# A change to a kernel

A Trainium2 kernel in Tile for eight cores. Each change is traced through the code before it is run; then its result is given, and at the end why.

## The inputs

From the reference program:

~~~python
D_MODEL = 1024
BATCH = 1
SEQ = 256
DEPTH = 2
N_ATTN = (DEPTH + 1) // 2
N_LRU = DEPTH // 2
N_DENSE = (DEPTH + 1) // 2
N_MOE = DEPTH // 2
N_HEADS = 8
HEAD_DIM = D_MODEL // N_HEADS // 2
V_DIM = 2 * HEAD_DIM
Q_BLOCK = 128
SCALE = HEAD_DIM ** -0.5
NEG_INF = -1e30
NUM_BUCKETS = 32
MAX_EXACT = NUM_BUCKETS // 2
MAX_DISTANCE = 128
D_RNN = 1280
N_LRU_BLOCKS = 10
LRU_BLOCK = D_RNN // N_LRU_BLOCKS
CONV_WIDTH = 4
LRU_C = 8.0
D_FF = 2816
N_EXPERTS = 8
TOP_K = 2
D_FF_EXPERT = 3584
NORM_EPS = 1e-6
SUBLN_EPS = 1e-5
kernel_name = "hybrid_diffattn_rglru_moe"
~~~

The reference program's inputs, by name, type and shape, before any split over the cores:

~~~text
x: bfloat16 [1, 256, 1024]
norm_mix: bfloat16 [2, 1024]
norm_ffn: bfloat16 [2, 1024]
norm_final: bfloat16 [1024]
rel_bias: bfloat16 [32, 8]
attn_w_qkv: bfloat16 [1, 1024, 3072]
attn_w_o: bfloat16 [1, 1024, 1024]
attn_lambda_q1: bfloat16 [1, 64]
attn_lambda_k1: bfloat16 [1, 64]
attn_lambda_q2: bfloat16 [1, 64]
attn_lambda_k2: bfloat16 [1, 64]
attn_subln: bfloat16 [1, 128]
lru_w_in: bfloat16 [1, 1024, 2560]
lru_conv_w: bfloat16 [1, 4, 1280]
lru_conv_b: bfloat16 [1, 1280]
lru_gate_a_w: bfloat16 [1, 10, 128, 128]
lru_gate_a_b: bfloat16 [1, 1280]
lru_gate_x_w: bfloat16 [1, 10, 128, 128]
lru_gate_x_b: bfloat16 [1, 1280]
lru_lambda: bfloat16 [1, 1280]
lru_w_out: bfloat16 [1, 1280, 1024]
ffn_w_gate: bfloat16 [1, 1024, 2816]
ffn_w_up: bfloat16 [1, 1024, 2816]
ffn_w_down: bfloat16 [1, 2816, 1024]
moe_router: bfloat16 [1, 1024, 8]
moe_w_gate: bfloat16 [1, 8, 1024, 3584]
moe_w_up: bfloat16 [1, 8, 1024, 3584]
moe_w_down: bfloat16 [1, 8, 3584, 1024]
~~~

## The kernel

This version passes the check below. Parts that the changes do not touch are left out, as marked.

~~~python
import math
import ml_dtypes
import numpy as np
import concourse.bass as bass
from concourse import mybir
f32 = mybir.dt.float32
f16 = mybir.dt.float16
bf = mybir.dt.bfloat16
i32 = mybir.dt.int32
u32 = mybir.dt.uint32
AF = mybir.ActivationFunctionType
ALU = mybir.AluOpType
AX = mybir.AxisListType
ET = mybir.EngineType
ALL = [list(range(8))]
DEPTH = 3
W8 = ("core_a", "core_b", "hbm")
PAIR = ("core_a", "core_b")
AG = "R p f -> S p R f"
def input_shard_spec():
    return {
        "rel_bias": (None, W8),
# ... lines 23 to 34 left out
def _bucket_onehot():
    m = np.arange(384)
    n = 255 - m
    nn = np.maximum(n, 0)
    nf = np.maximum(nn, 1).astype(np.float32)
    large = 16 + (np.log(nf / np.float32(16)) / np.float32(math.log(8.0)) * np.float32(16)).astype(np.int32)
    large = np.minimum(large, 31)
    b = np.where(n < 0, 32, np.where(nn < 16, nn, large))
    oh = np.zeros((33, 384), ml_dtypes.bfloat16)
    oh[b, m] = 1.0
    return oh
def _gather(tc, pairs):
    with tc.collective(replica_groups=ALL, shared_outs=[e for e, _ in pairs], sems=len(pairs)) as cc:
        sems = cc.sems
        incs = [cc.remote_dma_broadcast_einops(e, m, remote_sem=s, repeat=AG) for (e, m), s in zip(pairs, sems)]
        for (e, _), s, i in zip(pairs, sems, incs):
            cc.wait_inc(s, i, acquire=[e])
class _Exchanges:
    def __init__(self, tc, outs):
        self.cm = tc.collective(replica_groups=ALL, shared_outs=outs, sems=len(outs))
        self.cc = self.cm.__enter__()
        self.sems = list(self.cc.sems)
    def send(self, pairs, **pattern):
        now = [(e, m, self.sems.pop(0)) for e, m in pairs]
        incs = [self.cc.remote_dma_broadcast_einops(e, m, remote_sem=s, **pattern) for e, m, s in now]
        for (e, _, s), i in zip(now, incs):
            self.cc.wait_inc(s, i, acquire=[e])
    def gather(self, pairs):
        self.send(pairs, repeat=AG)
    def alltoall(self, pairs):
        self.send(pairs, rearrange="R p S f -> S p R f")
    def close(self):
        self.cm.__exit__(None, None, None)
def _alltoall(tc, pairs):
    with tc.collective(replica_groups=ALL, shared_outs=[e for e, _ in pairs], sems=len(pairs)) as cc:
        sems = cc.sems
        incs = [cc.remote_dma_broadcast_einops(e, m, remote_sem=s, rearrange="R p S f -> S p R f") for (e, m), s in zip(pairs, sems)]
        for (e, _), s, i in zip(pairs, sems, incs):
            cc.wait_inc(s, i, acquire=[e])
def kernel(tc, ins, outs, tap=None):
    with tc.manual_schedule(engines={ET.PE, ET.Activation, ET.DVE, ET.SP, ET.Pool}):
        _body(tc, ins, outs, tap)
def _body(tc, ins, outs, tap):
    nc = tc.nc
    S, V, A, T, G = nc.sync, nc.vector, nc.scalar, nc.tensor, nc.gpsimd
    out = outs[0]
    def stt(o, i0, sc, i1, op0, op1, **k):
        return V.scalar_tensor_tensor(out=o, in0=i0, scalar=sc, in1=i1, op0=op0, op1=op1, **k)
    def dump(pool, ap, n):
        ob = pool.tile([128, n], bf, name="ob")
        V.tensor_copy(ob[:], ap)
        S.dma_start(out=out[0:128, 0:n], in_=ob[:])
    NT = [4 if l % 2 == 0 else 3 for l in range(8)]
    wgm, wum, wdm = {}, {}, {}
    DEP = mybir.DependencyInfo(mybir.DependencyClass.Sync, mybir.DependencyReason.DATA)
    issued = []
    def bulk(o, i, gate=None):
        d = S.dma_start(out=o, in_=i)
        if gate is not None:
            tc.add_manual_dep(d.ins, gate.ins.name, DEP, reason="behind an exchange")
        if len(issued) >= DEPTH:
            tc.add_manual_dep(d.ins, issued[-DEPTH].ins.name, DEP, reason="shallow queue")
        issued.append(d)
    pending = []
    def pump(n, gate=None):
        for j in range(min(n, len(pending))):
            bulk(*pending.pop(0), gate=gate if j < DEPTH else None)
    def load_expert(pool, l):
        e = par_s + l if l % 2 == 0 else l - par_s
        st = par_s * 3 if l % 2 == 0 else par_s * 4
        n = NT[l] * 128
        g = 0 if l == 7 else l
        wgm[l] = pool.tile([128, 8, n], bf, name="wgm%d" % l, tag="wgm%d" % g)
        wum[l] = pool.tile([128, 8, n], bf, name="wum%d" % l, tag="wum%d" % g)
        wdm[l] = pool.tile([128, NT[l], 1024], bf, name="wdm%d" % l, tag="wdm%d" % g)
        for w, nm in ((wgm, "moe_w_gate"), (wum, "moe_w_up")):
            src = ins[nm][0, bass.ds(e, 1), :, bass.ds(st * 128, n)].rearrange("e (k p) f -> p (e k) f", p=128)
            for q in range(2):
                pending.append((w[l][:, 4 * q:4 * q + 4, :], src[:, 4 * q:4 * q + 4, :]))
        src = ins["moe_w_down"][0, bass.ds(e, 1), bass.ds(st * 128, n), :].rearrange("e (k p) f -> p (e k) f", p=128)
        for q in range(0, NT[l], 2):
            w = min(2, NT[l] - q)
            pending.append((wdm[l][:, q:q + w, :], src[:, q:q + w, :]))
    with tc.sbuf_pool(name="keep", bufs=1) as keep, tc.psum_pool(name="jp", bufs=1) as jp:
        wz = keep.tile([128, 512], bf, name="wz")
        V.memset(wz[:], 0.0)
        jk = jp.tile([128, 512], f32, name="jk")
        def warm(n):
            for _ in range(n):
                T.matmul(jk[:], lhsT=wz[:, 0:128], rhs=wz[:], start=True, stop=True)
        NEARLY = 5
        with tc.sbuf_pool(name="pre", bufs=1) as pre:
            idf = keep.tile([128, 128], f32, name="idf")
            G.memset(idf[:], 1.0)
            G.affine_select(out=idf[:], in_=idf[:], pattern=[[-1, 128]], compare_op=ALU.is_equal, fill=0.0, base=0, channel_multiplier=1)
            rbv = pre.tile([33, 1], bf, name="rbv")
            V.memset(rbv[32:33, :], -1e30)
            onef = keep.tile([128, 128], f32, name="onef")
            V.memset(onef[:], 1.0)
            oneb = keep.tile([128, 128], bf, name="oneb")
            V.memset(oneb[:], 1.0)
            n05 = keep.tile([128, 2], f32, name="n05")
            V.memset(n05[:], -0.5)
            idb = keep.tile([128, 128], bf, name="idb")
            V.tensor_copy(idb[:], idf[:])
            idh = keep.tile([128, 128], f16, name="idh")
            V.tensor_copy(idh[:], idf[:])
            io = keep.tile([128, 512], f16, name="io")
            G.iota(io[:], pattern=[[1, 512]], base=0, channel_multiplier=0, allow_small_or_imprecise_dtypes=True)
            iof = keep.tile([128, 8], f32, name="iof")
            G.iota(iof[:], pattern=[[1, 8]], base=0, channel_multiplier=0, allow_small_or_imprecise_dtypes=True)
            tri = keep.tile([128, 128], bf, name="tri")
# ... lines 147 to 149 left out
            oh = pre.tile([33, 384], bf, name="oh")
            x_sb = keep.tile([128, 2, 1024], bf, name="x_sb", tag="x3all")
            rows0 = pre.tile([8, 128], bf, name="rows0")
# ... lines 153 to 163 left out
            wqkv = pre.tile([128, 8, 3, 128], bf, name="wqkv")
# ... lines 165 to 167 left out
            rows = pre.tile([20, 128], bf, name="rows")
            lam4 = pre.tile([1, 4, 64], bf, name="lam4")
# ... lines 170 to 174 left out
            cols0 = pre.tile([128, 8], f32, name="cols0")
            cols = keep.tile([128, 20], f32, name="cols")
            x1T = pre.tile([128, 256], f32, name="x1T")
            x2T = pre.tile([128, 256], f32, name="x2T")
            oT_all = pre.tile([128, 8, 256], f16, name="oT_all", tag="xa")
            xall_f = pre.tile([128, 8, 256], f16, name="xall_f", tag="xb")
            sall_f = pre.tile([128, 8, 2], f32, name="sall_f")
            sall_l = pre.tile([128, 8, 2], f32, name="sall_l")
            dgc = pre.tile([128, 2, 4, 128], f16, name="dgc")
            xpad = pre.tile([128, 2, 260], f16, name="xpad")
            norm_at = {}
            def finish_norm(pool, sall, tag):
                s2 = pool.tile([128, 2], f32, name="s2_" + tag)
                norm_at[tag] = V.tensor_reduce(out=s2[:], in_=sall.rearrange("p r h -> p h r"), axis=AX.X, op=ALU.add)
                V.tensor_scalar(out=s2[:], in0=s2[:], scalar1=1.0 / 1024, scalar2=1e-6, op0=ALU.mult, op1=ALU.add)
                r = pool.tile([128, 2], f32, name="r_" + tag)
                G.tensor_tensor(out=r[:], in0=s2[:], in1=n05[:], op=ALU.pow)
                return r
            def spread(pool, ps, r, tag):
                d = pool.tile([128, 2, 128], f32, name="d_" + tag)
                for h in range(2):
                    V.tensor_scalar_mul(d[:, h, :], idf[:], r[:, h:h + 1])
                for h in range(2):
                    T.matmul(ps[:, h * 128:(h + 1) * 128], lhsT=onef[:], rhs=d[:, h, :], start=True, stop=True)
            tl = keep.tile([128, 2], f32, name="tl")
            def preload(func):
                A.activation(tl[:, 0:1], onef[:, 0:1], func)
            def sumsq(pool, ps, xT, tag):
                sq = pool.tile([128, 256], bf, name="sq_" + tag)
                A.activation(sq[:], xT, AF.Square)
                for h in range(2):
                    T.matmul(ps[:, h:h + 1], lhsT=sq[:, h * 128:h * 128 + 128], rhs=oneb[:, 0:1], start=True, stop=True)
                st = pool.tile([128, 2], f32, name="st_" + tag)
                norm_at["st_" + tag] = V.tensor_copy(st[:], ps[:, 0:2])
                return st
            with tc.psum_pool(name="ps0", bufs=1) as ps0, tc.sbuf_pool(name="at", bufs=1) as at:
                warm(5)
                gp = ps0.tile([1, 384], f32, name="gp", tag="m")
                T.matmul(gp[:], lhsT=rbv[:], rhs=oh[:], start=True, stop=True)
                gb = at.tile([1, 384], bf, name="gb")
                V.tensor_copy(gb[:], gp[:])
                bias = at.tile([128, 384], bf, name="bias")
# ... lines 217 to 220 left out
                par_t = keep.tile([128, 1], f32, name="par_t")
                par = par_t[:]
                wo = pre.tile([128, 8, 128], bf, name="wo")
                bulk(wo[:], ins["attn_w_o"][0].rearrange("(k p) f -> p k f", p=128))
                wgu = [keep.tile([128, 8, 384], bf, name="wgu%d" % j, tag=("wgm5", "wum5")[j]) for j in range(2)]
# ... lines 226 to 228 left out
                wd = keep.tile([128, 3, 1024], bf, name="wd", tag="wdm5")
                bulk(wd[:, 0:2, :], ins["ffn_w_down"][0, 0:256, :].rearrange("(t p) f -> p t f", p=128))
                bulk(wd[0:96, 2, :], ins["ffn_w_down"][0, 256:352, :])
                win = pre.tile([128, 8, 4, 128], bf, name="win")
# ... lines 233 to 235 left out
                gxw = pre.tile([128, 2, 2, 128], bf, name="gxw")
                bulk(gxw[:, :, 0, :], ins["lru_gate_a_w"][0, bass.ds(blk0, 2)].rearrange("b p f -> p b f"))
                bulk(gxw[:, :, 1, :], ins["lru_gate_x_w"][0, bass.ds(blk0, 2)].rearrange("b p f -> p b f"))
                wout = pre.tile([128, 10, 128], bf, name="wout")
                bulk(wout[:], ins["lru_w_out"][0].rearrange("(k p) f -> p k f", p=128))
                gf1 = keep.tile([128, 128], bf, name="gf1")
                S.dma_start(out=gf1[:], in_=ins["norm_ffn"][1:2, :].to_broadcast([128, 128]))
                gfo = keep.tile([128, 128], bf, name="gfo")
                S.dma_start(out=gfo[:], in_=ins["norm_final"][:].unsqueeze(0).to_broadcast([128, 128]))
                S.dma_start(out=par, in_=pti[bass.ds(par_s, 1), :].to_broadcast([128, 1]))
                rt = pre.tile([128, 8], bf, name="rt")
# ... lines 247 to 249 left out
                ss = at.tile([128, 2], f32, name="ss")
                junk = at.tile([128, 2, 1024], bf, name="junk")
                pc = ps0.tile([128, 8], bf, name="pc", tag="m")
# ... lines 253 to 256 left out
                xT_ps = [ps0.tile([128, 4, 256], bf, name="xT_ps%d" % i) for i in range(2)]
                xgT = at.tile([128, 8, 256], f16, name="xgT")
# ... lines 259 to 262 left out
                t0 = at.tile([128, 2], f32, name="t0")
                V.tensor_scalar(out=t0[:], in0=ss[:], scalar1=1.0 / 1024, scalar2=1e-6, op0=ALU.mult, op1=ALU.add)
                r0 = at.tile([128, 2], f32, name="r0")
# ... lines 266 to 275 left out
                q_ps = [ps0.tile([128, 256], f32, name="q_ps%d" % t) for t in range(2)]
                qT = at.tile([128, 2, 256], f16, name="qT")
                for k in range(8):
                    T.matmul(q_ps[0][:], lhsT=wqkv[:, k, 0, :], rhs=xgT[:, k, :], start=k == 0, stop=k == 7)
                rB = ps0.tile([128, 256], f32, name="rB", tag="xT_ps0")
                spread(at, rB, r0, "a")
                lp = at.tile([1, 2, 64], f32, name="lp")
                V.tensor_tensor(out=lp[:], in0=lam4[:, 0::2, :], in1=lam4[:, 1::2, :], op=ALU.mult)
                ls = at.tile([1, 2], f32, name="ls")
                V.tensor_reduce(out=ls[:], in_=lp[:], axis=AX.X, op=ALU.add)
                le = at.tile([1, 2], f32, name="le")
                A.activation(le[:], ls[:], AF.Exp)
                rBs = at.tile([128, 256], f32, name="rBs")
# ... lines 289 to 293 left out
                v_ps = ps0.tile([128, 2, 128], f32, name="v_ps", tag="xT_ps1")
                v = at.tile([128, 2, 128], f16, name="v")
                for k in range(8):
                    T.matmul(v_ps[:, 0, :], lhsT=xgT[:, k, 0:128], rhs=wqkv[:, k, 2, :], start=k == 0, stop=k == 7)
                RNG = [(0, 128), (128, 384)]
                sc = ps0.tile([128, 2, 512], f32, name="sc")
# ... lines 300 to 306 left out
                nl = at.tile([1, 1], f32, name="nl")
                stt(nl[:], le[:, 1:2], -0.2, le[:, 0:1], ALU.add, ALU.subtract)
                nl_ps = ps0.tile([128, 1], f32, name="nl_ps", tag="m")
                T.matmul(nl_ps[:], lhsT=onef[0:1, :], rhs=nl[:], start=True, stop=True)
                nlb = at.tile([128, 1], f32, name="nlb")
                for k in range(8):
                    T.matmul(v_ps[:, 1, :], lhsT=xgT[:, k, 128:256], rhs=wqkv[:, k, 2, :], start=k == 0, stop=k == 7)
                mx = [at.tile([128, 2], f32, name="mx%d" % i) for i in range(2)]
                sm = [at.tile([128, 2], f32, name="sm%d" % i) for i in range(2)]
                p_sb = [at.tile([128, 2, hi - lo], f16, name="p_sb%d" % lo) for lo, hi in RNG]
                oT = at.tile([128, 256], f16, name="oT")
# ... lines 318 to 325 left out
                pc1 = ps0.tile([128, 20], bf, name="pc1", tag="m")
# ... lines 327 to 329 left out
                BL = [[0], [0, 1]]
                a_sb = [at.tile([128, 128 * (1 + q)], f16, name="a_sb%d" % q) for q in range(2)]
                aT = [at.tile([128, 1 + q, 128], f16, name="aT%d" % q) for q in range(2)]
                on = [at.tile([128, 128], f16, name="on%d" % q) for q in range(2)]
                oj = [at.tile([128, 128], f32, name="oj%d" % q) for q in range(2)]
                tmp = [{nm: at.tile([128, 1], f32, name="t_%s%d" % (nm, q)) for nm in ("rs", "cf", "e0", "so", "to", "ro")} for q in range(2)]
                warm(2)
                def mix(q):
                    s0, t_ = sm[q][:, 0:1], tmp[q]
                    V.reciprocal(t_["rs"][:], sm[q][:, 1:2])
                    stt(t_["cf"][:], s0, nlb[:], t_["rs"][:], ALU.mult, ALU.mult)
                    stt(a_sb[q][:], p_sb[q][:, 1, :], t_["cf"][:], p_sb[q][:, 0, :], ALU.mult, ALU.add)
                    stt(t_["e0"][:], s0, 1e-5 / 0.64, s0, ALU.mult, ALU.mult)
                    for b_ in BL[q]:
                        T.transpose(aT_ps[q][:, b_, :], a_sb[q][:, b_ * 128:b_ * 128 + 128], idh[:])
                def weigh(q):
                    V.tensor_copy(aT[q][:], aT_ps[q][:])
                    for b_ in BL[q]:
                        T.matmul(o_ps[q][:], lhsT=aT[q][:, b_, :], rhs=v[:, b_, :], start=b_ == 0, stop=b_ == q)
                    A.activation(oj[q][:], o_ps[q][:], AF.Square, accum_out=tmp[q]["so"][:])
                def root(q):
                    stt(tmp[q]["to"][:], tmp[q]["so"][:], 1.0 / 128 / 0.64, tmp[q]["e0"][:], ALU.mult, ALU.add)
                    G.tensor_tensor(out=tmp[q]["ro"][:], in0=tmp[q]["to"][:], in1=n05[:, 0:1], op=ALU.pow)
                def scaled(q):
                    V.tensor_scalar_mul(on[q][:], o_ps[q][:], tmp[q]["ro"][:])
                    T.transpose(oT_ps[q][:], on[q][:], idh[:])
                def put(q):
                    return V.tensor_scalar_mul(oT[:, q * 128:q * 128 + 128], oT_ps[q][:], cols[:, 3:4])
                V.tensor_copy(cols[:], pc1[:])
                aT_ps = [ps0.tile([128, 1 + q, 128], f16, name="aT_ps%d" % q, tag=("q_ps0", "m")[q]) for q in range(2)]
                o_ps = [ps0.tile([128, 128], f32, name="o_ps%d" % q, tag=("q_ps1", "xT_ps1")[q]) for q in range(2)]
                mix(0)
                weigh(0)
                oT_ps = [ps0.tile([128, 128], f16, name="oT_ps%d" % q, tag=("xT_ps0", "q_ps0")[q]) for q in range(2)]
# ... lines 364 to 375 left out
                xo_ps = ps0.tile([128, 256], bf, name="xo_ps", tag="m")
# ... lines 377 to 379 left out
                xoT = at.tile([128, 256], f32, name="xoT")
                V.tensor_copy(xoT[:], xo_ps[:])
                xoTg = at.tile([128, 256], f32, name="xoTg")
                V.tensor_scalar_mul(xoTg[:], xoT[:], cols[:, 1:2])
                spl = pre.tile([128, 2], f32, name="spl")
                t2 = pre.tile([128, 2], f32, name="t2")
# ... lines 386 to 393 left out
                hb = pre.tile([128, 4], f32, name="hb")
                V.tensor_scalar_mul(hb[:], cols[:, 4:8], 0.5)
                rtg = pre.tile([128, 16], f32, name="rtg")
                x1_ps = ps0.tile([128, 256], f32, name="x1_ps", tag="xT_ps0")
                for k in range(8):
                    T.matmul(x1_ps[:], lhsT=wo[:, k, :], rhs=oT_all[:, k, :], start=k == 0, stop=k == 7)
                xg1 = pre.tile([128, 256], f16, name="xg1")
# ... lines 401 to 404 left out
                sp_ps = ps0.tile([128, 2], f32, name="sp_ps", tag="m")
# ... lines 406 to 411 left out
                sp4 = pre.tile([128, 2], f32, name="sp4")
                nsp4 = pre.tile([128, 2], f32, name="nsp4")
                V.tensor_scalar_mul(sp4[:], spl[:], 4.0)
                V.tensor_scalar_mul(nsp4[:], spl[:], -4.0)
                x1Tg = pre.tile([128, 256], f32, name="x1Tg")
                V.tensor_scalar_mul(x1Tg[:], x1T[:], cols[:, 0:1])
            with tc.psum_pool(name="ps1", bufs=1, reuse_waits="tile") as ps1, tc.sbuf_pool(name="ff", bufs=1, reuse_waits="tile") as ff:
                rf = ps1.tile([128, 256], f32, name="rf")
                rfs = ff.tile([128, 256], f32, name="rfs")
                dn = [ps1.tile([128, 2, 256], f32, name="dn%d" % i) for i in range(4)]
                aT_f = ff.tile([128, 3, 256], f16, name="aT_f")
                dT = ff.tile([128, 8, 256], f16, name="dT")
                HW = [128, 128, 96]
                gu_f = {}
                def up_f(t):
                    w = HW[t]
                    if t == 2:
                        gu_f[t] = [ps1.tile([128, 256], f32, name="gu_f2%d" % j, tag=("rf", "gu_f0")[j])[:] for j in range(2)]
                    else:
                        gu = ps1.tile([128, 2, 256], f32, name="gu_f%d" % t, tag="gu_f%d" % t)
                        gu_f[t] = [gu[:, j, :] for j in range(2)]
                    for j in range(2):
                        for k in range(8):
                            T.matmul(gu_f[t][j][0:w], lhsT=wgu[j][:, k, t * 128:t * 128 + w], rhs=xall_f[:, k, :], start=k == 0, stop=k == 7)
                def act_f(t):
                    w = HW[t]
                    tg, tu, sg = [ff.tile([128, 256], f32, name="%s%d" % (nm, t)) for nm in ("tg", "tu", "sgf")]
                    V.tensor_tensor(out=tg[0:w], in0=gu_f[t][0][0:w], in1=rfs[0:w], op=ALU.mult)
                    A.activation(sg[0:w], tg[0:w], AF.Silu)
                    V.tensor_tensor(out=tu[0:w], in0=gu_f[t][1][0:w], in1=rfs[0:w], op=ALU.mult)
                    V.tensor_tensor(out=aT_f[0:w, t, :], in0=tu[0:w], in1=sg[0:w], op=ALU.mult)
                def down_f(t):
                    w = HW[t]
                    for k in range(8):
                        T.matmul(dn[k // 2][:, k % 2, :], lhsT=wd[0:w, t, k * 128:k * 128 + 128], rhs=aT_f[0:w, t, :], start=t == 0 and k % 2 == 0, stop=t == 2 and k % 2 == 1)
                r1 = finish_norm(ff, sall_f[:], "f")
                up_f(0)
# ... lines 449 to 458 left out
                for i in range(4):
                    dT_at = (A.copy if i % 2 else V.tensor_copy)(dT[:, 2 * i:2 * i + 2, :], dn[i][:])
                dall = pre.tile([128, 8, 256], f16, name="dall", tag="xc")
                xall_l = pre.tile([128, 8, 256], f16, name="xall_l", tag="xa")
                ex = _Exchanges(tc, [dall[:], xall_l[:], sall_l[:]])
                ex.alltoall([(dall[:], dT[:])])
                pump(2, dT_at)
                warm(13)
                V.tensor_scalar_mul(rtg[:, 0:8], rt[:], cols[:, 2:3])
                for j in range(2):
                    V.tensor_copy(rtg[:, 8 + j:16:2], rtg[:, 1 - j:8:2])
                x2_ps = ps1.tile([128, 256], f32, name="x2_ps", tag="gu_f0")
                for k in range(8):
                    T.matmul(x2_ps[:], lhsT=idh[:], rhs=dall[:, k, :], start=k == 0, stop=k == 7)
                xg2 = pre.tile([128, 256], f16, name="xg2")
# ... lines 474 to 477 left out
                sp2_ps = ps1.tile([128, 2], f32, name="sp2_ps", tag="gu_f1")
                st2 = sumsq(pre, sp2_ps, x2T[:], "l")
                pump(10, norm_at["st_l"])
                preload(AF.Exp)
                ex.gather([(xall_l[:], xg2[:]), (sall_l[:], st2[:])])
                ex.close()
                x2o_ps = ps1.tile([128, 2, 128], f32, name="x2o_ps", tag="rf")
                for h in range(2):
                    T.transpose(x2o_ps[:, h, :], x2T[:, h * 128:h * 128 + 128], idf[:])
                x2o = keep.tile([128, 2, 128], f32, name="x2o")
                V.tensor_copy(x2o[:], x2o_ps[:])
                warm(9)
            with tc.psum_pool(name="ps2", bufs=1, reuse_waits="tile") as ps2, tc.sbuf_pool(name="lr", bufs=1, reuse_waits="tile") as lr:
                def t22(nm, dt=f32):
                    return lr.tile([128, 2, 256], dt, name=nm)
                y, xc = t22("y", f16), t22("xc", f16)
                ta, ti, av, a2, tz, hs, gg, g2 = [t22(n) for n in ("ta", "ti", "av", "a2", "tz", "hs", "gg", "g2")]
                yall = [pre.tile([128, 8, 256], f16, name="yall%d" % b, tag=("xb", "xc")[b]) for b in range(2)]
                rb = ps2.tile([128, 256], f32, name="rb")
                rbs = lr.tile([128, 256], f32, name="rbs")
                xb_ps = [ps2.tile([128, 256], f32, name="xb_ps%d" % i) for i in range(2)]
                gt_ps = [ps2.tile([128, 256], f32, name="gt_ps%d" % i) for i in range(2)]
                cv_ps = [ps2.tile([128, 256], f32, name="cv_ps%d" % i) for i in range(2)]
                r2 = finish_norm(lr, sall_l[:], "l")
                load_expert(keep, 5)
                def proj(ps, j, ks):
                    for k in ks:
                        T.matmul(ps[:], lhsT=win[:, k, j, :], rhs=xall_l[:, k, :], start=k == 0, stop=k == 7)
                def pad(b_):
                    V.tensor_tensor(out=xpad[:, b_, 3:259], in0=xb_ps[b_][:], in1=rbs[:], op=ALU.mult)
                def conv(b_):
                    for j in range(4):
                        T.matmul(cv_ps[b_][:], lhsT=dgc[:, b_, j, :], rhs=xpad[:, b_, j:j + 256], start=j == 0, stop=j == 3)
                    A.activation(xc[:, b_, :], cv_ps[b_][:], AF.Identity, bias=cols[:, 10 + b_:11 + b_])
                gx_ps = [[None, None], [None, None]]
                def gates(b_):
                    for j in range(2):
                        gx_ps[b_][j] = ps2.tile([128, 256], f32, name="gx%d%d" % (b_, j), tag="%s_ps%d" % (("xb", "cv")[j], b_))
                        T.matmul(gx_ps[b_][j][:], lhsT=gxw[:, b_, j, :], rhs=xc[:, b_, :], start=True, stop=True)
# ... lines 517 to 524 left out
                def rec(b_):
                    A.activation(ta[:, b_, :], gx_ps[b_][0][:], AF.Tanh, scale=0.5, bias=hb[:, b_:b_ + 1])
                    A.activation(av[:, b_, :], ta[:, b_, :], AF.Exp, scale=nsp4[:, b_:b_ + 1], bias=nsp4[:, b_:b_ + 1])
# ... lines 528 to 540 left out
                def a_part(b_):
                    V.tensor_tensor(out=a2[:, b_, :], in0=av[:, b_, :], in1=av[:, b_, :], op=ALU.mult)
                    stt(tz[:, b_, :], a2[:, b_, :], 1.0, tz[:, b_, :], ALU.add, ALU.mult)
                def g_part(b_):
                    V.tensor_tensor(out=gg[:, b_, :], in0=gt_ps[b_][:], in1=rbs[:], op=ALU.mult)
                    V.tensor_tensor(out=g2[:, b_, :], in0=gg[:, b_, :], in1=gg[:, b_, :], op=ALU.mult)
                    stt(g2[:, b_, :], g2[:, b_, :], 1.0 / 0.044715, gg[:, b_, :], ALU.add, ALU.mult)
                    A.activation(g2[:, b_, :], g2[:, b_, :], AF.Tanh, scale=0.044715 * math.sqrt(2.0 / math.pi))
# ... lines 549 to 565 left out
                x3all = keep.tile([128, 8, 256], f16, name="x3all", tag="x3all")
                st3all = keep.tile([128, 8, 34], f32, name="st3all")
                ex = _Exchanges(tc, [yall[0][:], yall[1][:], st3all[:], x3all[:]])
                ex.gather([(yall[b_][:], y[:, b_, :]) for b_ in range(2)])
                pump(3, y_at)
                warm(26)
                x3T_ps = ps2.tile([128, 256], f32, name="x3T_ps", tag="xb_ps0")
                x3_ps = ps2.tile([128, 2, 128], f32, name="x3_ps", tag="cv_ps0")
                for b_ in range(2):
                    for R in range(5):
                        T.matmul(x3T_ps[:], lhsT=wout[:, 2 * R + b_, :], rhs=yall[b_][:, R, :], start=b_ + R == 0, stop=b_ == 1 and R == 4)
                    for h in range(2):
                        for R in range(5):
                            T.matmul(x3_ps[:, h, :], lhsT=yall[b_][:, R, h * 128:h * 128 + 128], rhs=wout[:, 2 * R + b_, :],
                                     start=b_ + h + R == 0, stop=b_ + h == 2 and R == 4)
                x3T = lr.tile([128, 256], f32, name="x3T")
                V.tensor_tensor(out=x3T[:], in0=x3T_ps[:], in1=x2T[:], op=ALU.add)
                sq3 = lr.tile([128, 256], bf, name="sq3")
                A.activation(sq3[:], x3T[:], AF.Square)
                preload(AF.Silu)
                lg_ps = ps2.tile([128, 2, 17], f32, name="lg_ps", tag="xb_ps1")
                for h in range(2):
# ... lines 588 to 590 left out
                st3 = lr.tile([128, 34], f32, name="st3")
                V.tensor_copy(st3[:], lg_ps[:].rearrange("p a f -> p (a f)"))
                x3o = keep.tile([128, 2, 128], f32, name="x3o")
# ... lines 594 to 596 left out
                x3g = keep.tile([128, 256], f16, name="x3g")
                x3g_at = V.tensor_tensor(out=x3g[:].rearrange("p (a f) -> p a f", a=2), in0=x3o[:], in1=gf1[:].unsqueeze(1).to_broadcast([128, 2, 128]), op=ALU.mult)
                ex.gather([(st3all[:], st3[:]), (x3all[:], x3g[:])])
                ex.close()
                warm(8)
        with tc.sbuf_pool(name="mo", bufs=1, reuse_waits="tile") as mo, tc.psum_pool(name="ps3", bufs=1, reuse_waits="tile") as ps3:
            sgs = [mo.tile([128, 256], bf, name="sg%d" % i) for i in range(2)]
            ybs = [mo.tile([128, 8, 256], f16, name="yb%d" % i) for i in range(2)]
            gus = [ps3.tile([128, 2, 256], f32, name="gu%d" % i) for i in range(3)]
            for z in gus:
                A.copy(z[:], wz[:].rearrange("p (a f) -> p a f", a=2))
            for z in sgs:
                V.memset(z[:], 0.0)
# ... lines 610 to 613 left out
            lg = mo.tile([128, 2, 8], f32, name="lg")
            V.tensor_reduce(out=lg[:], in_=sv[:, :, bass.ds(par_s * 8, 8), :], axis=AX.X, op=ALU.add)
            rr = mo.tile([128, 2], f32, name="rr")
            V.tensor_reduce(out=rr[:], in_=sv[:, :, 16, :], axis=AX.X, op=ALU.add)
# ... lines 618 to 621 left out
            m8 = mo.tile([128, 2, 8], f32, name="m8")
            i8 = mo.tile([128, 2, 8], u32, name="i8")
            oh2 = mo.tile([128, 2, 2, 8], f32, name="oh2")
            M = mo.tile([128, 2, 8], bf, name="M")
# ... lines 626 to 629 left out
            i8f = mo.tile([128, 2, 2], f32, name="i8f")
# ... lines 631 to 634 left out
            pos_ps = ps3.tile([128, 3, 8], f32, name="pos_ps", tag="dp0")
# ... lines 636 to 639 left out
            T.matmul(pos_ps[:, 2, :], lhsT=oneb[:], rhs=M[:, 1, :], start=False, stop=True)
            warm(4)
            rM = mo.tile([128, 2, 8], f32, name="rM")
            V.tensor_tensor(out=rM[:], in0=M[:], in1=rr[:].unsqueeze(2).to_broadcast([128, 2, 8]), op=ALU.mult)
            pos = mo.tile([128, 3, 8], f32, name="pos")
            V.tensor_copy(pos[:], pos_ps[:])
            cnt = pos[:, 2, :]
            regi = mo.tile([1, 16], i32, name="regi")
            V.tensor_scalar_max(regi[:, 0:8], cnt[0:1], 1.0)
            P = [mo.tile([128, 2, 256], bf, name="P%d" % l, tag="P%d" % (l % 2)) for l in range(8)]
            def build_p(l):
                for h in range(2):
                    V.tensor_scalar(out=P[l][:, h, :], in0=io[:, 0:256], scalar1=pos[:, h, l:l + 1], scalar2=rM[:, h, l:l + 1], op0=ALU.is_equal, op1=ALU.mult)
                    yield
            for _ in build_p(0):
                pass
            pairc = mo.tile([128, 4], f32, name="pairc")
            base = mo.tile([128, 4], f32, name="base")
# ... lines 658 to 661 left out
            off = mo.tile([128, 2, 8], f32, name="off")
# ... lines 663 to 669 left out
            Y = mo.tile([128, 8, 768], f16, name="Y")
            xg = [mo.tile([128, 8, 256], bf, name="xgm%d" % l, tag="xgm%d" % (l % 2)) for l in range(8)]
            ac = [mo.tile([128, 4, 256], bf, name="ac%d" % l, tag="ac%d" % (l % 2)) for l in range(8)]
            sT = [T.shape_register(i) for i in range(4)]
            sA = [A.shape_register(i) for i in range(6)]
            def load(eng, i, lo, hi):
                return nc.s_assert_within(eng.value_load(regi[0:1, i:i + 1]), lo, hi, skip_runtime_bounds_check_because="counts of 256 tokens, at least 1, and their sums below 512")
            def set_t(l):
                n = load(T, l, 1, 256)
                T.move_shape([sT[l % 4]], [[(1, n)]])
            def set_a(l):
                n = load(A, l, 1, 256)
                A.move_shape([sA[l % 3]], [[(1, n)]])
                A.move_shape([sA[3 + l % 3]], [[(1, n), (256, 2)]])
            def gather(l, kp):
                s = sT[l % 4]
                gp = ps3.tile([128, 2, 256], f32, name="gp%d_%d" % (l, kp), tag=("ga0", "ga1", "dp0", "dp1")[kp if l == 0 else kp % 2])
                for j in range(2):
                    k = 2 * kp + j
                    for h in range(2):
                        T.matmul(gp[:, j, :].shape_from_register(s), lhsT=x3all[:, k, h * 128:h * 128 + 128],
                                 rhs=P[l][:, h, :].shape_from_register(s), start=h == 0, stop=h == 1)
                sa = sA[3 + l % 3]
                A.activation(xg[l][:, 2 * kp:2 * kp + 2, :].shape_from_register(sa), gp[:].shape_from_register(sa), AF.Copy)
            ctr = [0]
            def up(l, t):
                s = sT[l % 4]
                gu = gus[ctr[0] % 3]
                sg_ = sgs[ctr[0] % 2]
                ctr[0] += 1
                for j, w in enumerate((wgm[l], wum[l])):
                    for k in range(8):
                        T.matmul(gu[:, j, :].shape_from_register(s), lhsT=w[:, k, t * 128:t * 128 + 128],
                                 rhs=xg[l][:, k, :].shape_from_register(s), start=k == 0, stop=k == 7)
                A.activation(sg_[:].shape_from_register(sA[l % 3]), gu[:, 0, :].shape_from_register(sA[l % 3]), AF.Silu)
                V.tensor_tensor(out=ac[l][:, t, :], in0=sg_[:], in1=gu[:, 1, :], op=ALU.mult)
            def down(l, kps):
                s = sT[l % 4]
                yb = ybs[l % 2]
                for kp in kps:
                    dp = ps3.tile([128, 2, 256], f32, name="dp%d_%d" % (l, kp), tag="dp%d" % (kp % 2))
                    for j in range(2):
                        k = 2 * kp + j
                        for t in range(NT[l]):
                            T.matmul(dp[:, j, :].shape_from_register(s), lhsT=wdm[l][:, t, k * 128:k * 128 + 128],
                                     rhs=ac[l][:, t, :].shape_from_register(s), start=t == 0, stop=t == NT[l] - 1)
                    sa = sA[3 + l % 3]
                    A.activation(yb[:, 2 * kp:2 * kp + 2, :].shape_from_register(sa), dp[:].shape_from_register(sa), AF.Copy)
                if 3 not in kps:
                    return
                if l < 6:
                    G.tensor_copy(Y[:, :, bass.ds(load(G, 8 + l, 0, 512), 256)], yb[:])
                else:
                    V.tensor_copy(Y[:, :, bass.ds(vo6[0], 256)], yb[:])
            vo6, vo7 = [], []
            def down_last():
                l, s = 7, sT[7 % 4]
                dps = [gus[(ctr[0] + kp) % 3] for kp in range(4)]
                def part(kp, ts):
                    for j in range(2):
                        k = 2 * kp + j
                        for t in ts:
                            T.matmul(dps[kp][:, j, :].shape_from_register(s), lhsT=wdm[l][:, t, k * 128:k * 128 + 128],
                                     rhs=ac[l][:, t, :].shape_from_register(s), start=j + t == 0, stop=j == 1 and t == NT[l] - 1)
                for kp in range(2):
                    part(kp, range(NT[l] - 1))
                for kp in range(4):
                    part(kp, range(NT[l] - 1 if kp < 2 else 0, NT[l]))
                    dp = dps[kp]
                    if kp % 2:
                        A.activation(Y[:, 2 * kp:2 * kp + 2, bass.ds(vo7[1], 256)], dp[:], AF.Copy)
                    else:
                        V.tensor_copy(Y[:, 2 * kp:2 * kp + 2, bass.ds(vo7[0], 256)], dp[:])
            gt = mo.tile([128, 2, 2], f32, name="gt")
            sl = mo.tile([128, 2, 2, 2], f32, name="sl")
            def slots():
                dv = mo.tile([128, 2], f32, name="dv")
                V.tensor_tensor(out=dv[:], in0=m8[:, :, 0], in1=m8[:, :, 1], op=ALU.subtract)
                yield
                V.tensor_tensor(out=dv[:], in0=dv[:], in1=rr[:], op=ALU.mult)
                yield
                A.activation(dv[:], dv[:], AF.Tanh, scale=0.5)
                yield
                V.tensor_scalar(out=gt[:, :, 0], in0=dv[:], scalar1=0.5, scalar2=0.5, op0=ALU.mult, op1=ALU.add)
                yield
                V.tensor_scalar(out=gt[:, :, 1], in0=dv[:], scalar1=-0.5, scalar2=0.5, op0=ALU.mult, op1=ALU.add)
                yield
                slo = mo.tile([128, 2, 2, 2], f32, name="slo")
                for o in range(2):
                    slot = mo.tile([128, 2, 8], f32, name="slot%d" % o)
                    ohs = mo.tile([128, 2, 2, 8], f32, name="ohs%d" % o)
                    V.tensor_tensor(out=slot[:], in0=pos[:, 0:2, :], in1=off[:, o, :].unsqueeze(1).to_broadcast([128, 2, 8]), op=ALU.add)
                    yield
                    V.tensor_tensor(out=ohs[:], in0=oh2[:], in1=slot[:].unsqueeze(2).to_broadcast([128, 2, 2, 8]), op=ALU.mult)
                    yield
                    V.tensor_reduce(out=slo[:, o], in_=ohs[:], axis=AX.X, op=ALU.add)
                    yield
                sd = mo.tile([128, 2, 2], f32, name="sd")
                V.tensor_tensor(out=sd[:], in0=slo[:, 1], in1=slo[:, 0], op=ALU.subtract)
                yield
                stt(sl[:, 0], sd[:], par, slo[:, 0], ALU.mult, ALU.add)
                yield
                stt(sd[:], sd[:], par, slo[:, 1], ALU.mult, ALU.subtract)
                yield
                V.tensor_scalar_mul(sl[:, 1], sd[:], -1.0)
                yield
            Gma = keep.tile([128, 2, 4, 256], f16, name="Gma")
            pgas = [keep.tile([128, 2, 512], f16, name="pga%d" % o, tag=("wum1", "wdm1")[o]) for o in range(2)]
            def combine_matrix(o):
                pga = pgas[o]
                for h in range(2):
                    pg2 = mo.tile([128, 512], f16, name="pg2%d%d" % (o, h), tag="pg2")
                    V.tensor_scalar(out=pga[:, h, :], in0=io[:], scalar1=sl[:, o, h, 0:1], scalar2=gt[:, h, 0:1], op0=ALU.is_equal, op1=ALU.mult)
                    yield
                    V.tensor_scalar(out=pg2[:], in0=io[:], scalar1=sl[:, o, h, 1:2], scalar2=gt[:, h, 1:2], op0=ALU.is_equal, op1=ALU.mult)
                    yield
                    V.tensor_tensor(out=pga[:, h, :], in0=pga[:, h, :], in1=pg2[:], op=ALU.add)
                    yield
            def combine_transposed(o):
                pga = pgas[o]
                Gp = ps3.tile([128, 4, 256], f16, name="Gp%d" % o, tag="dp%d" % o)
                for q in range(4):
                    for h in range(2):
                        T.transpose(Gp[:, q, h * 128:h * 128 + 128], pga[:, h, q * 128:q * 128 + 128], idh[:])
                for q in range(4):
                    (A.copy if q % 2 else V.tensor_copy)(Gma[:, o, q], Gp[:, q])
            def all_background():
                def some_slots():
                    for i, _ in enumerate(slots()):
                        if i < 3 or i % 3 == 2:
                            yield
                def matrices():
                    for o in range(2):
                        yield from combine_matrix(o)
# ... lines 804 to 809 left out
            background = all_background()
            def step(n):
                for _ in range(n):
                    next(background, None)
            set_t(0)
            set_a(0)
            for kp in range(4):
                gather(0, kp)
            set_t(1)
            set_t(2)
            set_a(1)
            for l in range(8):
                more = l < 7
                up(l, 0)
                step(1)
                if more:
                    gather(l + 1, 0)
                if l == 7:
                    vo6.append(load(V, 14, 0, 512))
                    vo7.append(load(V, 15, 0, 512))
                    vo7.append(load(A, 15, 0, 512))
                if l:
                    down(l - 1, [0] if more else [0, 1])
                up(l, 1)
                step(1)
                if l:
                    down(l - 1, [1, 2] if more else [2, 3])
                if more:
                    gather(l + 1, 1)
                if NT[l] == 4:
                    up(l, 2)
                    step(2)
                if more:
                    gather(l + 1, 2)
                    if l:
                        down(l - 1, [3])
                    gather(l + 1, 3)
                if l < 5:
                    set_t(l + 3)
                up(l, NT[l] - 1)
                step(more)
                if l < 6:
                    set_a(l + 2)
            down_last()
            yr = [keep.tile([128, 8, 256], f16, name="yr%d" % i, tag=("wgm2", "wum2")[i]) for i in range(2)]
            _alltoall(tc, [(yr[i][:], Y[:, :, i * 256:i * 256 + 256]) for i in range(2)])
            step(99)
            warm(3)
            combine_transposed(0)
            warm(6)
            combine_transposed(1)
            warm(7)
            Yt = keep.tile([128, 2, 4, 128], f16, name="Yt", tag="wgm3")
            x4o = mo.tile([128, 2, 128], f32, name="x4o")
            pay = mo.tile([128, 2, 128], bf, name="pay")
            payf = mo.tile([128, 2], f32, name="payf")
            sj = mo.tile([128, 2, 128], f32, name="sj")
            xp = [ps3.tile([128, 128], f32, name="xp%d" % h, tag="gu%d" % h) for h in range(2)]
            def turn(i, o):
                yp = ps3.tile([128, 2, 128], f32, name="yp%d%d" % (i, o), tag=("ga0", "ga1", "dp0", "dp1")[2 * i + o])
                for q in range(2):
                    for k in range(4):
                        T.matmul(yp[:, q, :], lhsT=yr[i][:, 2 * k + o, q * 128:q * 128 + 128], rhs=idh[:], start=k == 0, stop=k == 3)
                (A.copy if o else V.tensor_copy)(Yt[:, o, 2 * i:2 * i + 2, :], yp[:])
            def merge(i, os):
                for h in range(2):
                    for o in os:
                        for q in (2 * i, 2 * i + 1):
                            T.matmul(xp[h][:], lhsT=Gma[:, o, q, h * 128:h * 128 + 128], rhs=Yt[:, o, q, :], start=o + q == 0, stop=o == 1 and q == 3)
            turn(0, 0)
            turn(0, 1)
            turn(1, 0)
            merge(0, (0, 1))
            turn(1, 1)
            merge(1, (0,))
            merge(1, (1,))
            for h in range(2):
                V.tensor_tensor(out=x4o[:, h, :], in0=xp[h][:], in1=x3o[:, h, :], op=ALU.add)
# ... lines 888 to 892 left out
            pfall = mo.tile([128, 8, 2], f32, name="pfall")
            pall = keep.tile([128, 8, 256], bf, name="pall", tag="wdm2")
            _gather(tc, [(pfall[:], payf[:]), (pall[:], pay[:].rearrange("p a f -> p (a f)"))])
            pv = pall[:].rearrange("p r (a f) -> p a r f", a=2)
            fs = mo.tile([128, 2], f32, name="fs")
            V.tensor_reduce(out=fs[:], in_=pfall[:].rearrange("p r a -> p a r"), axis=AX.X, op=ALU.add)
            V.tensor_scalar(out=fs[:], in0=fs[:], scalar1=1.0 / 1024, scalar2=1e-6, op0=ALU.mult, op1=ALU.add)
            fr = mo.tile([128, 2], f32, name="fr")
            G.tensor_tensor(out=fr[:], in0=fs[:], in1=n05[:], op=ALU.pow)
            ob = keep.tile([128, 2, 1024], bf, name="ob", tag="wgm1")
# ... lines 903 to 906 left out
~~~

## The check

Each version is built for the chip and then run in the instruction-level simulator with its race detector on. The run must end, and the outputs must be finite and agree with the reference within bounds. A version can fail by a data race, a semaphore race, a deadlock, NaN or inf, wrong values, a read of memory that it has not written, or a refusal by the build. The simulator fills memory that was never written with NaN and refuses most reads of bytes that still belong to an earlier tile. Tile gives a tile its slot at its first write; tiles of one tag take their slots in the order in which the code first writes them, while other ready work may be reordered; a deadlock over slots is found when the kernel is built.

## Change 1, to the kernel above

~~~diff
--- before.py
+++ after.py
@@ -601,11 +601,12 @@
                 warm(8)
         with tc.sbuf_pool(name="mo", bufs=1, reuse_waits="tile") as mo, tc.psum_pool(name="ps3", bufs=1, reuse_waits="tile") as ps3:
             sgs = [mo.tile([128, 256], bf, name="sg%d" % i) for i in range(2)]
+            sg7 = sgs + [mo.tile([128, 256], bf, name="sg2")]
             ybs = [mo.tile([128, 8, 256], f16, name="yb%d" % i) for i in range(2)]
             gus = [ps3.tile([128, 2, 256], f32, name="gu%d" % i) for i in range(3)]
             for z in gus:
                 A.copy(z[:], wz[:].rearrange("p (a f) -> p a f", a=2))
-            for z in sgs:
+            for z in sg7:
                 V.memset(z[:], 0.0)
             load_expert(mo, 6)
             load_expert(keep, 7)
@@ -703,6 +704,36 @@
                                  rhs=xg[l][:, k, :].shape_from_register(s), start=k == 0, stop=k == 7)
                 A.activation(sg_[:].shape_from_register(sA[l % 3]), gu[:, 0, :].shape_from_register(sA[l % 3]), AF.Silu)
                 V.tensor_tensor(out=ac[l][:, t, :], in0=sg_[:], in1=gu[:, 1, :], op=ALU.mult)
+            def last():
+                l, s, n = 7, sT[7 % 4], NT[7]
+                bank = [gus[(ctr[0] + t) % 3] for t in range(n)]
+                for j, w in enumerate((wgm[l], wum[l])):
+                    for q in range(2):
+                        for t in range(n):
+                            for k in range(4 * q, 4 * q + 4):
+                                T.matmul(bank[t][:, j, :].shape_from_register(s), lhsT=w[:, k, t * 128:t * 128 + 128],
+                                         rhs=xg[l][:, k, :].shape_from_register(s), start=k == 0, stop=k == 7)
+                    if j == 0:
+                        for t in range(n):
+                            A.activation(sg7[t][:].shape_from_register(sA[l % 3]), bank[t][:, 0, :].shape_from_register(sA[l % 3]), AF.Silu)
+                            step(1)
+                for t in range(n):
+                    V.tensor_tensor(out=ac[l][:, t, :], in0=sg7[t][:], in1=bank[t][:, 1, :], op=ALU.mult)
+                dps = bank + [ps3.tile([128, 2, 256], f32, name="dp7_3", tag="dp0")]
+                def part(kp, ts):
+                    for j in range(2):
+                        k = 2 * kp + j
+                        for t in ts:
+                            T.matmul(dps[kp][:, j, :].shape_from_register(s), lhsT=wdm[l][:, t, k * 128:k * 128 + 128],
+                                     rhs=ac[l][:, t, :].shape_from_register(s), start=j + t == 0, stop=j == 1 and t == n - 1)
+                for kp in range(4):
+                    part(kp, range(n - 1))
+                for kp in range(4):
+                    part(kp, range(n - 1, n))
+                    if kp % 2:
+                        A.activation(Y[:, 2 * kp:2 * kp + 2, bass.ds(vo7[1], 256)], dps[kp][:], AF.Copy)
+                    else:
+                        V.tensor_copy(Y[:, 2 * kp:2 * kp + 2, bass.ds(vo7[0], 256)], dps[kp][:])
             def down(l, kps):
                 s = sT[l % 4]
                 yb = ybs[l % 2]
@@ -722,24 +753,6 @@
                 else:
                     V.tensor_copy(Y[:, :, bass.ds(vo6[0], 256)], yb[:])
             vo6, vo7 = [], []
-            def down_last():
-                l, s = 7, sT[7 % 4]
-                dps = [gus[(ctr[0] + kp) % 3] for kp in range(4)]
-                def part(kp, ts):
-                    for j in range(2):
-                        k = 2 * kp + j
-                        for t in ts:
-                            T.matmul(dps[kp][:, j, :].shape_from_register(s), lhsT=wdm[l][:, t, k * 128:k * 128 + 128],
-                                     rhs=ac[l][:, t, :].shape_from_register(s), start=j + t == 0, stop=j == 1 and t == NT[l] - 1)
-                for kp in range(2):
-                    part(kp, range(NT[l] - 1))
-                for kp in range(4):
-                    part(kp, range(NT[l] - 1 if kp < 2 else 0, NT[l]))
-                    dp = dps[kp]
-                    if kp % 2:
-                        A.activation(Y[:, 2 * kp:2 * kp + 2, bass.ds(vo7[1], 256)], dp[:], AF.Copy)
-                    else:
-                        V.tensor_copy(Y[:, 2 * kp:2 * kp + 2, bass.ds(vo7[0], 256)], dp[:])
             gt = mo.tile([128, 2, 2], f32, name="gt")
             sl = mo.tile([128, 2, 2, 2], f32, name="sl")
             def slots():
@@ -818,47 +831,42 @@
             set_t(1)
             set_t(2)
             set_a(1)
-            for l in range(8):
-                more = l < 7
+            for l in range(7):
                 up(l, 0)
                 step(1)
-                if more:
-                    gather(l + 1, 0)
-                if l == 7:
-                    vo6.append(load(V, 14, 0, 512))
-                    vo7.append(load(V, 15, 0, 512))
-                    vo7.append(load(A, 15, 0, 512))
+                gather(l + 1, 0)
                 if l:
-                    down(l - 1, [0] if more else [0, 1])
+                    down(l - 1, [0])
                 up(l, 1)
                 step(1)
                 if l:
-                    down(l - 1, [1, 2] if more else [2, 3])
-                if more:
-                    gather(l + 1, 1)
+                    down(l - 1, [1, 2])
+                gather(l + 1, 1)
                 if NT[l] == 4:
                     up(l, 2)
                     step(2)
-                if more:
-                    gather(l + 1, 2)
-                    if l:
-                        down(l - 1, [3])
-                    gather(l + 1, 3)
+                gather(l + 1, 2)
+                if l:
+                    down(l - 1, [3])
+                gather(l + 1, 3)
                 if l < 5:
                     set_t(l + 3)
                 up(l, NT[l] - 1)
-                step(more)
+                step(1)
                 if l < 6:
                     set_a(l + 2)
-            down_last()
+            vo6.append(load(V, 14, 0, 512))
+            vo7.append(load(V, 15, 0, 512))
+            vo7.append(load(A, 15, 0, 512))
+            down(6, range(4))
+            last()
             yr = [keep.tile([128, 8, 256], f16, name="yr%d" % i, tag=("wgm2", "wum2")[i]) for i in range(2)]
             _alltoall(tc, [(yr[i][:], Y[:, :, i * 256:i * 256 + 256]) for i in range(2)])
             step(99)
-            warm(3)
             combine_transposed(0)
-            warm(6)
+            warm(4)
             combine_transposed(1)
-            warm(7)
+            warm(4)
             Yt = keep.tile([128, 2, 4, 128], f16, name="Yt", tag="wgm3")
             x4o = mo.tile([128, 2, 128], f32, name="x4o")
             pay = mo.tile([128, 2, 128], bf, name="pay")
@@ -878,8 +886,9 @@
                             T.matmul(xp[h][:], lhsT=Gma[:, o, q, h * 128:h * 128 + 128], rhs=Yt[:, o, q, :], start=o + q == 0, stop=o == 1 and q == 3)
             turn(0, 0)
             turn(0, 1)
+            warm(1)
+            merge(0, (0, 1))
             turn(1, 0)
-            merge(0, (0, 1))
             turn(1, 1)
             merge(1, (0,))
             merge(1, (1,))
~~~

### Trace

1. Hunks in diff order, no judgement.
   - Setup: a third `sg2` [128, 256] bf (512 bytes per partition), `sg7 = sgs + [sg2]`; the zero loop runs over `sg7`.
   - `last()` added: expert 7's gate, up and down products over three `gus` banks plus a new PSUM tile `dp7_3`, tag `dp0`. `down_last()` removed.
   - Main loop shortened to `range(7)`; the register loads, `down(6, range(4))` and `last()` follow it.
   - `warm` counts around `combine_transposed` change; they write only `jk`.
   - Tail: `warm(1)` and `merge(0, (0, 1))` now come before `turn(1, 0)`.

2. Third gate buffer. Who writes the whole of `sg2` before it is read in full by `in0=sg7[t][:]`? `for z in sg7: V.memset(z[:], 0.0)` does, on all 256 columns; the Silu then overwrites the first n. The operand is bf16 SBUF, as for `sg0` and `sg1`. The growth is half a KiB.

3. Bank choice in `last()`. `ctr[0]` is the sum of `NT` for l = 0..6: 4+3+4+3+4+3+4 = 25, and 25 % 3 = 1. So `bank` is gu1, gu2, gu0, all distinct, and `n = NT[7]` = 3. The last `up(6, 3)` used `ctr` 24, which is gu0. Its Silu and DVE reads come before expert 7's writes in program order and touch the same tile, so a tracked dependency separates them.

4. Interleaved accumulation. For j = 0, q = 0 the order is bank[0] k 0..3, bank[1] k 0..3, bank[2] k 0..3; q = 1 repeats with k 4..7. Does one group's `start` clear another's bits while it is open? The Trainium skill's PSUM page says that the first-matmul flag clears bits over the 2 KiB bank of the output. Each `gu` tile is 2 × 256 × 4 = 2048 bytes, a whole bank, so the three groups are apart. At j = 1, k = 0 the start clears the bits of the finished gate half but not its data. The gate values survive for the Silu.

5. ScalarE reads `bank[t][:, 0, :]` while TensorE next writes `bank[t][:, 1, :]`: can they collide? Both are accesses to one tile and one bank by two engines, and Tile serializes such a pair. The j = 1 matmuls therefore wait for that bank's Silu. The DVE product of `bank[t][:, 1, :]` follows the k = 7 matmul by a read-after-write dependency.

6. Shape registers. Expert 7 uses `sT[3]`, set by `set_t(7)` at l = 4; its former user, expert 3, finished `down(3)` in that iteration before `set_t`. `sA[1]` and `sA[4]` are set by `set_a(7)` at l = 5, after `down(4, [3])`. `down(6)` uses `sT[2]` (set at l = 3, after expert 2's last use in `down(2, [3])`) and `sA[3]`, set at l = 4 after `down(3, [3])`. All hold the right counts.

7. Moved loads and `down(6)`. `vo6.append(load(V, 14, 0, 512))` precedes `down(6, range(4))`, which indexes `vo6[0]` at its end; `vo7` has two entries before `last()`. `down(6)` writes dp0, dp1, dp0, dp1 for kp 0..3 and reads them at the register shape. At l = 6 `down(5, [3])` still runs, because the loop body keeps it. Experts 0 to 5 therefore keep all four kp, and 6 gets its four here.

8. Down product of expert 7. `part(kp, range(2))` begins with `start=j + t == 0`: j = 0, t = 0 clears the bank. At j = 1, t = 0 the bits are clear, so it overwrites. The second pass with t = 2 adds. Four groups are open together in gu1, gu2, gu0 and dp0, four different banks. The writes to `bank[t]` wait for the DVE product that read its up half. The sums in the first n columns are correct.

9. Full-width evacuation. `A.activation(Y[:, 2 * kp:2 * kp + 2, bass.ds(vo7[1], 256)], dps[kp][:], AF.Copy)` and its DVE twin read all 2 × 256 columns, while `part` writes only `dps[kp][:, j, :].shape_from_register(s)`, n columns of each half. Who wrote the columns from n to 255? For kp 0, 1, 2 the tiles are `gus`, filled whole by `A.copy(z[:], wz[:]...)` at setup and still the same tiles, so the rest is finite data under that name.

10. The same question for kp = 3. `dps[3]` is `ps3.tile([128, 2, 256], f32, name="dp7_3", tag="dp0")`, a new tile. Its slot comes at its first write, `part(3, range(2))`, and its only writers are the matmuls of `part(3, ...)`. No copy of zeros covers it. With n the token count of expert 7, `load(T, l, 1, 256)` over 256 tokens with two choices among eight experts, n averages 64. Columns n..255 of each half were last written, if at all, under dp6_2 or earlier `dp0` tenants (`pos_ps`, `gp0_2`, other `dp` tiles).

11. Does any line narrow that read? At kp = 3 the odd branch takes `dps[kp][:]` with no shape register, unlike `down`, which reads `dp[:].shape_from_register(sa)`. The removed `down_last()` took its fourth block from `gus[(ctr[0] + 3) % 3]`, an initialised tile, so the removal took that cover away. The read therefore reaches bytes that still belong to an earlier tile, which the simulator refuses. Only n = 256 on a core would escape it.

12. Remaining places. Three `step(1)` calls replace two for expert 7, and `step(99)` drains the rest; part of `all_background` is left out, so its inner order is not judged. `Gp0` follows `dp7_3` in tag `dp0`, and `yp10` follows `Gp0`. The `gu0` and `gu1` slots pass to `xp` after the copies to `Y`. PSUM tags remain three gu, two ga, two dp and `jk`, eight banks.

13. Tail. `merge(0, (0, 1))` reads `Yt[:, o, 0:2]`, written by `turn(0, 0)` and `turn(0, 1)`, both earlier. Its `start` is at o = q = 0, and the later merges of q = 2, 3 add into the same `xp` bank, which no other group shares. `yp10` and `yp11` keep their order within dp0 and dp1.

14. Weighing. Accumulation, banks, registers and the tail hold. One fault stands, on every schedule with realistic counts: the full read of `dp7_3`, of which only n columns per half were written. The forecast is a refused read of another tile's bytes, before any output is compared.

Verdict before the run: it reads memory that it has not written, or goes out of bounds (chance of passing: 5 in 100).

### Result

The version read memory that it had not written, or went out of bounds.

~~~text
concourse.bass_interp.WorkerFailure: Worker process crashed during simulation: 1 (exit code 1), 2 (exit code 1), 3 (exit code 1), 4 (exit code 1), 5 (exit code 1), 6 (exit code 1), 7 (exit code 1), 8 (exit code 1)
Worker 1 raised RuntimeError: Attempt to read data for psum tensor dp7_3_2236 (id: 112) accessed memory that's potentially conflicting with
- dn2_526 (line 421, id: 25)
- gt_ps0_738 (line 499, id: 37)
~~~

## Trying a fix

Steps 10 and 11 found it. Worker 1 refuses the full read of `dp7_3`; the conflicting bytes are those of `dn2` (line 421) and `gt_ps0` (line 499). One repair is to fill all 512 columns first.

~~~diff
--- before.py
+++ after.py
@@ -721,4 +721,5 @@
                     V.tensor_tensor(out=ac[l][:, t, :], in0=sg7[t][:], in1=bank[t][:, 1, :], op=ALU.mult)
                 dps = bank + [ps3.tile([128, 2, 256], f32, name="dp7_3", tag="dp0")]
+                A.copy(dps[3][:], wz[:].rearrange("p (a f) -> p a f", a=2))
                 def part(kp, ts):
                     for j in range(2):
~~~

The zeros become the first write of `dp7_3`, over its whole bank, so its slot waits for `dp6_2` to be evacuated, and the matmuls wait for the copy. Their `start` overwrites the first n columns and the rest stays zero, finite for `Y`. No tile or bank is added, and the ScalarE copy waits on nothing issued later, so no cycle arises. The remaining risk is a fault in the new order of `last()` or the tail that the crash hid. Chance of passing: 88 in 100.

The patched version passed the check.

The run confirms that a zero copy over `dp7_3`, placed before `part(3, ...)`, removes the refused read, and it shows no second fault; the patched version was not run on a chip. The patch cures the fault and keeps the whole change. It adds one dependency: the kp = 3 matmuls wait for one more ScalarE write, itself behind the evacuation of `dp6_2`. The printed lines show no other place to mend.

## Why change 1 failed

The deciding rule is stated with the check: most reads of bytes that still belong to an earlier tile are refused, and this one was. A new tile does not inherit what stood in its slot.

Before the change, every bank of `down_last()` came from `gus`, which `A.copy(z[:], wz[:]...)` had filled whole under the same tile names.

On a chip (not run) the stale columns likely do no harm. They are finite results of this kernel, and the passing version also carries unneeded `gus` columns into `Y`. Lines computing the offsets are left out.

The trace in hindsight. The forecast of the trace was right. Steps 9 to 11 decided it: the full-column read, the new tile under `dp0`, and no narrowing shape register at kp = 3.

Step 10 is false in one attribution: "were last written, if at all, under dp6_2 or earlier `dp0` tenants". The owners reported are `dn2` and `gt_ps0`, tiles of the earlier pools `ps1` and `ps2`, neither of tag `dp0`.

The recounts hold: `ctr[0]` 25, remainder 1, banks gu1, gu2, gu0, average 64, eight PSUM banks. The patched version shows no second fault in accumulation, registers or tail order under this check. Step 12 set aside the left-out inside of `all_background`, and the verdict did not rest on it.

To carry over. When a change moves a result from a pre-filled buffer to a fresh tile, compare the columns its register-shaped matmuls write with the columns its evacuation reads, and find the line that fills the rest under that name.
